# A change to a kernel

A Trainium2 kernel in raw Bass. Each change is traced through the code before it is run; then its result is given, and at the end why.

## The inputs

From the reference program:

~~~python
D_MODEL = 1024
BATCH = 1
SEQ = 512
DEPTH = 1
DEC_BATCH = 8
DEC_SEQ = 4
PAST_LEN = 4096
PAGE_SIZE = 128
MIX_DIM = D_MODEL
CONV_DIM = MIX_DIM // 2
CONV_HEADS = 8
CONV_WIDTH = 3
SSM_DIM = MIX_DIM - CONV_DIM
SSM_GROUP = 16
SSM_GROUPS = SSM_DIM // SSM_GROUP
SSM_STATE = 64
IN_DIM = 3 * CONV_DIM + SSM_DIM
N_EXPERT_GROUPS = 4
EXPERTS_PER_GROUP = 8
N_EXPERTS = N_EXPERT_GROUPS * EXPERTS_PER_GROUP
TOP_K = 2
D_EXPERT = D_MODEL // 4
N_MOD = 6
EPS = 1e-6
DT_MIN = 1e-3
DT_MAX = 1e-1
kernel_name = 'hymba_conv_s5_hmoe_adaln_step'
~~~

The reference program's inputs, by name, type and shape:

~~~text
x_prompt: float32 [1, 512, 1024]
x_sample: float32 [8, 4, 1024]
state_conv: float32 [1, 8, 2, 512]
state_ssm_re: float32 [1, 8, 32, 64]
state_ssm_im: float32 [1, 8, 32, 64]
c_prompt: float32 [1, 1024]
c_sample: float32 [8, 1024]
w_ada: float32 [1, 1024, 6144]
b_ada: float32 [1, 6144]
norm1_g: float32 [1, 1024]
norm2_g: float32 [1, 1024]
w_in: float32 [1, 1024, 2048]
conv_w: float32 [1, 3, 512]
lambda_re: float32 [1, 32, 64]
lambda_im: float32 [1, 32, 64]
log_dt: float32 [1, 32]
ssm_b_re: float32 [1, 32, 64, 16]
ssm_b_im: float32 [1, 32, 64, 16]
ssm_c_re: float32 [1, 32, 16, 64]
ssm_c_im: float32 [1, 32, 16, 64]
ssm_d: float32 [1, 512]
w_glu: float32 [1, 512, 512]
b_glu: float32 [1, 512]
out_norm_conv_g: float32 [1, 512]
out_norm_ssm_g: float32 [1, 512]
w_out: float32 [1, 1024, 1024]
w_router_group: float32 [1, 1024, 4]
b_router_group: float32 [1, 4]
w_router_expert: float32 [1, 4, 1024, 8]
b_router_expert: float32 [1, 4, 8]
w_expert_gate: float32 [1, 32, 1024, 256]
w_expert_up: float32 [1, 32, 1024, 256]
w_expert_down: float32 [1, 32, 256, 1024]
final_norm_g: float32 [1024]
~~~

## The kernel

This version passes the check below. Parts that the changes do not touch are left out, as marked.

~~~python
from contextlib import ExitStack
import math
import concourse.bass as bass
from concourse import mybir
F32 = mybir.dt.float32
BF16 = mybir.dt.bfloat16
I32 = mybir.dt.int32
ALU = mybir.AluOpType
ACT = mybir.ActivationFunctionType
AX_X = mybir.AxisListType.X
P = 128
D = 1024
KT = D // P
NP_TOK, NB, NS = 512, 8, 4
NS_TOK = NB * NS
TOK = NP_TOK + NS_TOK
HTOK = TOK // 2
HP = (HTOK, NP_TOK - HTOK)
TILES = [(0, 128), (128, 128), (256, 128), (384, 128), (512, 32)]
ROWS = 1 + NB
QC = 128
FT = 4
CH = 8
NC = NP_TOK // CH
YC = NB + NC
UC = YC + NB
GR, GH, ST = 32, 16, 64
NJ = GR // 2
# ... lines 29 to 37 left out
PAIRS = NE // 2
ROWS2 = 2 * CAP
# ... lines 40 to 75 stand in the diff
    jobs += [("ss", 0, "v")]
    jobs += [("gl", (m, h), "a") for m in range(FT) for h in range(2)]
    jobs += [("mc", (0, 0), "a"), ("mc", (0, 1), "a"), ("mc", (1, 0), "a"), ("ss", 1, "v"), ("m4", 0, "v")]
    for step in OUT_SEQ:
        kind, i = step[:2], int(step[2])
# ... lines 81 to 93 left out
def build(nc, t):
    ctx = ExitStack()
    with ctx:
        def sem(name):
            return ctx.enter_context(nc.semaphore(name))
        arena_start = -(-nc.sbuf_base // 32) * 32
        arena = ctx.enter_context(nc.sbuf_tensor("arena", [P, KB(207.5)], F32))
        banks = [ctx.enter_context(nc.psum_tensor(f"bank{b}", [P, 512], F32)) for b in range(8)]
        def at(k, *shape, rows=P, dt=F32):
            n = 1
            for s in shape:
                n *= s
            words = n if dt != BF16 else (n + 1) // 2
            v = arena[0:rows, KB(k):KB(k) + words]
            if dt != F32:
                v = v.bitcast(dt)
            if len(shape) == 1:
                return v
            names = "abcd"[:len(shape)]
            return v.rearrange(f"p ({' '.join(names)}) -> p {' '.join(names)}",
                               **{names[i]: shape[i] for i in range(1, len(shape))})
        def bc3(v, shape):
            for _ in range(len(shape) - v.ndim):
                v = v.unsqueeze(v.ndim)
            return v.to_broadcast(shape)
# ... lines 119 to 123 left out
                slot_at(116, 133, 124, 141), slot_at(149, 157, 165, 177), slot_at(181, 189, 197, 201)]
        w_p = [at(48, NJ, CH, GH), at(56, NJ, CH, GH)]
# ... lines 126 to 138 stand in the diff
        skip_t = at(114, GR, GH, rows=GH)
        skip = at(112, 8, FT, 7, rows=GH)
# ... lines 141 to 144 left out
        hT = at(116, KT, TOK)
        gates = at(116, 4, D)
        WT = [at(133, NJ, P), at(141, NJ, P)]
        gates_s = at(133, 4, D, rows=NS_TOK)
        CA = [at(149, NJ, CH + 1, GH), at(158, NJ, CH + 1, GH)]
        u_ph = at(167, FT, CH, UC)
        x1 = at(149, 5, D)
        par = at(177, 2560)
# ... lines 153 to 158 stand in the diff
        def tmp_at(*shape):
            return at(195, *shape)
        st_s, st_tmp = at(132, 2, NJ, NB), at(114, NJ, NB)
        junk_x = at(116, D)
        w_tmp = at(200, NJ, GH)
        S = [at(195, NJ, UC), at(200, NJ, UC)]
        sq = at(195.5, FT, TOK)
        sqc = at(105, FT, TOK)
        ident = at(205, P)
# ... lines 168 to 174 stand in the diff
        r8 = small[:, 352:368]
        st_p = small[:, 432:464].rearrange("p (r j) -> p r j", r=2)
        ms = small[:, 384:389]
# ... lines 178 to 193 left out
        lam = par_at(3, NJ)
        lr, li, ldt = lam[:, 0, :], lam[:, 1, :], lam[:, 2, :]
        bc = par_at(4, NJ * GH)
        b_in = [bc[:, r, :].rearrange("p (j h) -> p j h", h=GH) for r in range(2)]
        c_in = [bc[:, 2 + r, :].rearrange("p (j h) -> p j h", h=GH) for r in range(2)]
        bb = [par_at(NJ, GH), par_at(NJ, GH)]
        pw = [par_at(NJ, CH + 1), par_at(NJ, CH + 1)]
        dt_, k_, r_, ang, sin_h, den, am1, fr, fi = (par_at(NJ) for _ in range(9))
# ... lines 202 to 233 left out
        xT = at(169, KT, ROWS2)
# ... lines 235 to 239 left out
        junk = at(80, D)
        x1_back = [at(k, D) for k in (116, 120, 124, 133, 137)]
# ... lines 242 to 249 stand in the diff
        bank_free = {"a": sem("bank_free_act"), "v": sem("bank_free_dve")}
        dchain, achain, pchain = sem("dve_chain"), sem("act_chain"), sem("pool_chain")
# ... lines 252 to 258 stand in the diff
        T_zero, T_built = sem("T_zero"), sem("T_built")
        scan_done, states_ready, state_out = sem("scan_done"), sem("states_ready"), sem("state_out")
        cv_ready, conv_done = sem("cv_ready"), sem("conv_done")
        mod_row_ready, late_ready = sem("mod_row_ready"), sem("late_ready")
        gt2_in, fg_in, mod_stored = sem("gt2_in"), sem("fg_in"), sem("mod_stored")
# ... lines 264 to 281 left out
        idx_step, h0_in, hs_ready = sem("idx_step"), sem("h0_in"), sem("hs_ready")
# ... lines 283 to 293 left out
        mod_d = nc.dram_tensor("mod_rows", [ROWS, 4, D], F32, kind="Internal").ap()
# ... lines 295 to 297 left out
        def job(name, key=0):
            return JOB_OF[(name, key)]
        def bank(n):
            return banks[n % 8]
        def wait_full(eng, n):
            eng.wait_ge(bank_full, n + 1)
        def wait_emptied(eng, n):
            owner, count = emptied(n)
            eng.wait_ge(bank_free[owner], count)
# ... lines 307 to 312 left out
            return p * (16 * each * uses) + 16 * each * (k // NSLOT + 1)
        block = ctx.enter_context(nc.Block())
# ... lines 315 to 323 stand in the diff
            def quarters(dst, row, blocks, done):
                src = row.rearrange("r (c j n) -> r c j n", c=blocks, j=4)
                for j in range(4):
                    sp.dma_start(dst[32 * j:32 * (j + 1), :, :], src[0:1, :, j, :].partition_broadcast(32)).then_inc(done, 16)
            for kind, c, part, b, after in STREAM:
                if after is not None:
                    wait_full(sp, job(*after))
                kts = FT if kind == "glu" or part is not None else KT
                src = t["w_glu"] if kind == "glu" else t["w_" + kind][c]
# ... lines 333 to 342 stand in the diff
                s = k % NSLOT
                for h in range(2):
                    sp.dma_start(slot[s][h], t["w_exp"][k][:, 2048 * h:2048 * h + 2048].rearrange("p (k n) -> p k n", k=4)
                                 ).then_inc(in_full[s][h], 16)
            def load_down(k):
                s = k % NSLOT
                for h in range(2):
                    a = KT * 512 + D * h
                    sp.dma_start(slot[s][2 + h], t["w_exp"][k][:, a:a + D]).then_inc(down_full[s], 16)
            def load_rest(p):
                for k in range(NSLOT, NE):
                    sp.wait_ge(gu_done, count(p, (k - NSLOT) // 2 + 1))
                    load(k)
                sp.wait_ge(down_done, count(p, PAIRS - 1))
                sp.dma_start(at(116, 2, D), x1_d[0:2 * P, :].rearrange("(i p) d -> p i d", i=2)).then_inc(x1_landed, 16)
                for i, (t0, n) in enumerate(TILES):
                    if i >= 2:
                        sp.dma_start(x1_back[i][0:n, :], x1_d[t0:t0 + n, :]).then_inc(x1_landed, 16)
            wait_full(sp, job("YT", (3, 1)))
            sp.wait_ge(states_ready, 1)
            for k in (0, 1):
                load(k)
                load_down(k)
            wait_full(sp, job("gl", (FT - 1, 1)))
            load(2)
            wait_full(sp, job("mc", (3, 1)))
            load(3)
            wait_full(sp, job("ms", (3, 1)))
            load_down(2)
            load_down(3)
            sp.wait_ge(h2_ready, 5)
            sp.wait_ge(x1_stored, 16 * 5)
            load(4)
            load(5)
            for b in range(2):
                sp.wait_ge(gathered[b], 16)
            load_down(4)
            load_down(5)
            sp.wait_ge(h2_stored[0], 16 * 3)
            sp.wait_ge(h2_stored[1], 16 * 2)
# ... lines 383 to 385 left out
            sp.wait_ge(route_ready, 1)
            passes = sp.value_load(npass[0:1, 0:1], min_val=1, max_val=RANKS)
            with sp.If(passes > 1):
                with sp.Fori(1, passes) as p:
                    sp.wait_ge(pass_open, p + 1)
                    load(0)
                    load_down(0)
                    sp.wait_ge(x1_landed, p * 64)
# ... lines 394 to 397 left out
            def store_y(i):
                t0, n = TILES[i]
                sp.wait_ge(y_ready, i + 1)
                dst = t["y_prompt"][t0:t0 + n, :] if i < 4 else t["y_sample"]
                sp.dma_start(dst, x2[i][0:n, :]).then_inc(y_out, 16)
            sp.dma_start(gt2_p, mod_d[0:1, 3, :].partition_broadcast(P)).then_inc(gt2_in, 16)
            sp.dma_start(fg, t["final_g"]).then_inc(fg_in, 16)
            sp.wait_ge(x1_landed, passes * 64)
            for b in range(NB):
                sp.dma_start(gt2_s[NS * b:NS * (b + 1), :],
                             mod_d[1 + b:2 + b, 3, :].partition_broadcast(NS)).then_inc(gt2_in, 16)
            sp.wait_ge(pass_open, passes + 1)
            for i, (t0, n) in enumerate(TILES):
                sp.dma_start(y01[i][0:n], y_d[2 * t0:2 * (t0 + n), :].rearrange("(t k) d -> t k d", k=2)).then_inc(y_in[i], 16)
            for i in range(5):
                store_y(i)
            sp.wait_ge(y_out, 16 * 5)
        @block.gpsimd
        def _(pool):
            def link(ins):
                link.n += 1
                ins.then_inc(pchain, 1)
                pool.wait_ge(pchain, link.n)
# ... lines 421 to 484 left out
            for p, i in enumerate(ORDER):
# ... lines 486 to 491 left out
                pool.dma_start(h2_d[t0:t0 + n, :], h2[p % 2][0:n, :]).then_inc(h2_stored[p % 2], 16)
# ... lines 493 to 499 left out
            def gather(p, c):
# ... lines 501 to 503 left out
                pool.sem_inc(rows_go, 1)
# ... lines 505 to 508 left out
            def scatter(p, c):
                pool.wait_ge(ya_ready, count(p, c + 1))
                pool.wait_ge(yv_ready, count(p, c + 1))
                pool.sem_inc(rows_go, 1)
# ... lines 513 to 528 left out
        def _(act):
            def link(ins):
                link.n += 1
                ins.then_inc(achain, 1)
                act.wait_ge(achain, link.n)
            link.n = 0
            def done(ins):
                ins.then_inc(bank_free["a"], 1)
            act.wait_ge(c_loaded, 16)
            nc.scalar.activation(sil_e, cT, ACT.Exp, scale=-1.0).then_inc(silu_e, 1)
            act.wait_ge(small_set, 1)
            for i, (t0, n) in enumerate(TILES):
                act.wait_ge(x_in[i], 16)
                if i > 0:
# ... lines 543 to 554 stand in the diff
                n = job("xT", (i, 0))
                wait_full(act, n)
# ... lines 557 to 566 stand in the diff
                    n = job("zu", (f, h))
                    wait_full(act, n)
                    c0 = NB + h * (HTOK // CH)
                    ins = nc.scalar.activation(u_ph[:, f, :, c0:c0 + HP[h] // CH],
                                               bank(n)[:, 0:HP[h]].rearrange("p (c l) -> p l c", l=CH), ACT.Copy)
                    if h == 1:
                        src = bank(n)[:, HP[1]:HTOK].rearrange("p (b s) -> p s b", b=NB)
# ... lines 574 to 579 stand in the diff
                    wait_full(act, n)
                    done(nc.scalar.activation(WT[r][:, 4 * q:4 * q + 4, :].rearrange("p j n -> p (j n)"),
                                              bank(n)[:, :], ACT.Copy))
            for f in range(FT):
                for h in range(2):
                    n = job("U1", (f, h))
# ... lines 586 to 591 stand in the diff
                    n = job("G", (e, q))
                    wait_full(act, n)
                    done(nc.scalar.activation(g_sb[:, 8 * q + e:8 * q + 8:2, :],
                                              bank(n)[0:GH, :].rearrange("p (j n) -> p j n", j=4), ACT.Copy))
            for q in range(0, 8, 2):
                n = job("U2", q)
# ... lines 598 to 616 stand in the diff
            for q in range(4):
# ... lines 618 to 642 left out
            def conv_half(i, h):
# ... lines 644 to 648 left out
                done(nc.scalar.activation(mix_t[q % 4][0:rows, :], bank(n)[0:rows, :], ACT.Copy,
                                          scale=rstd_m[0:rows, i:i + 1]))
# ... lines 651 to 659 left out
            def square(i):
# ... lines 661 to 664 left out
                if p >= 2:
                    act.wait_ge(h2_stored[p % 2], 16 * (p // 2))
                    wait_full(act, job("hT", (ORDER[p - 2], 1)))
# ... lines 668 to 736 left out
        def _(dve):
            V = nc.vector
            def link(ins):
                link.n += 1
                ins.then_inc(dchain, 1)
                dve.wait_ge(dchain, link.n)
            link.n = 0
            def done(ins):
                done.n += 1
                ins.then_inc(bank_free["v"], 1)
                dve.wait_ge(bank_free["v"], done.n)
            done.n = 0
            def tt(out, a, b, op):
                link(V.tensor_tensor(out, a, b, op))
            def ts(out, a, s1, op0, s2=None, op1=None):
                if op1 is None:
                    link(V.tensor_scalar(out, a, s1, None, op0))
                else:
                    link(V.tensor_scalar(out, a, s1, s2, op0, op1))
            def stt(out, a, s, b, op0, op1):
                link(V.scalar_tensor_tensor(out=out, in0=a, scalar=s, in1=b, op0=op0, op1=op1))
            def cmul(o, a, b, tmp_, conj=False, neg_im=False):
                tt(o[0], a[0], b[0], ALU.mult)
                tt(tmp_, a[1], b[1], ALU.mult)
                tt(o[0], o[0], tmp_, ALU.add if conj else ALU.subtract)
                tt(o[1], a[0], b[1], ALU.mult)
                tt(tmp_, a[1], b[0], ALU.mult)
                if neg_im:
                    stt(o[1], o[1], -1.0, tmp_, ALU.mult, ALU.subtract)
                else:
                    tt(o[1], o[1], tmp_, ALU.subtract if conj else ALU.add)
            MAGIC = 1.5 * 2.0 ** 23
            def exp_exact(out, x, k, r, bits):
# ... lines 770 to 778 left out
                stt(out, out, 1.0, bits.bitcast(F32), ALU.add, ALU.mult)
            dve.wait_ge(silu_e, 1)
            ts(sil_e, sil_e, 1.0, ALU.add)
# ... lines 782 to 788 stand in the diff
            tt(x_, li, dt_, ALU.mult)
            ts(k_, x_, 1.0 / (2.0 * math.pi), ALU.mult, MAGIC, ALU.add)
# ... lines 791 to 793 left out
            V.tensor_scalar(ang, ang, 3.1415925, -3.1415925, ALU.min, ALU.max).then_inc(ang_ready, 1)
            def ada_rows(c):
                n = job("ada", c)
                wait_full(dve, n)
                done(V.tensor_tensor(mod_first[:, c, :], bank(n)[:, 0:QC], first_bias[:, c, :], ALU.add))
# ... lines 799 to 806 stand in the diff
            a = [pw[0][:, :, 1], pw[1][:, :, 1]]
            tt(a[0], mag, cos_a, ALU.mult)
# ... lines 809 to 840 stand in the diff
            link(V.reciprocal(den, den))
            ts(am1, a[0], -1.0, ALU.add)
# ... lines 843 to 872 stand in the diff
                cur = o
            link(V.memset(E[0][:, :, 0:1], 1.0))
            link(V.memset(E[1][:, :, 0:1], 0.0))
            have = 1
# ... lines 877 to 900 left out
            dve.sem_inc(scan_done, 1)
            dve.wait_ge(T_built, 16 * CH)
            link(V.memset(cv_p[:, :, 0:2], 0.0))
            wait_emptied(dve, job("zc", (FT - 1, 1)))
            samples = y_conv[:, :, NP_TOK:TOK].rearrange("p f (b s) -> p f b s", s=NS)
            for f in range(FT):
                for h in range(2):
# ... lines 908 to 912 left out
                    if h == 1:
                        link(ins)
                        ins = V.tensor_tensor(cv_s[:, f, :, 2:], bank(n)[:, HP[1]:HTOK].rearrange("p (b s) -> p b s", s=NS),
# ... lines 916 to 921 stand in the diff
                                 (samples[:, f], lambda k: cv_s[:, f, :, k:k + NS])):
                    ts(out, src(0), fvec[:, f, 4:5], ALU.mult)
# ... lines 924 to 926 left out
            wait_emptied(dve, job("ada", 11))
            tt(mod_late, mod_late, late_bias, ALU.add)
            stt(mod_late[:, 4:6, :], mod_late[:, 4:6, :], 1.0, g2_q, ALU.add, ALU.mult)
            dve.sem_inc(late_ready, 1)
# ... lines 931 to 936 left out
            dve.sem_inc(conv_done, 1)
            def sum_squares(v):
                tt(v[:, 0:2, :], v[:, 0:2, :], v[:, 2:4, :], ALU.add)
                tt(v[:, 0, :], v[:, 0, :], v[:, 1, :], ALU.add)
                dve.sem_inc(squares_summed, 1)
# ... lines 942 to 945 left out
            dve.sem_inc(states_ready, 1)
            dve.wait_ge(sqc_ready, 1)
            sum_squares(sqc)
            def mean_squares(which):
                n = job("ss", which)
                wait_full(dve, n)
                c0 = 5 * which
# ... lines 953 to 958 left out
            dve.sem_inc(yconv_ready, 1)
            wait_emptied(dve, job("gl", (FT - 1, 1)))
            tt(sg, sg, yT, ALU.mult)
            dve.sem_inc(ysm_ready, 1)
# ... lines 963 to 965 left out
            dve.sem_inc(ymix_ready, 1)
            sum_squares(sq)
            mean_squares(1)
            dve.sem_inc(msm_ready, 1)
# ... lines 970 to 1143 left out
            for i in range(5):
                for c in range(2):
                    V.tensor_scalar(dg[i][c], ident, wk[:, i, c:c + 1], None, ALU.mult).then_inc(dg_ready, 1)
            dve.wait_ge(gt2_in, 16 * (1 + NB))
            dve.wait_ge(fg_in, 16)
            def add_up(i):
# ... lines 1150 to 1153 left out
                for h in range(2):
                    src = banks[(2 * i + h) % 8][0:rows, :] if i < 4 else banks[0][rows * h:rows * (h + 1), :]
                    V.tensor_tensor(a_[:, 512 * h:512 * h + 512], src, gt[:, 512 * h:512 * h + 512], ALU.mult).then_inc(comb_free, 1)
# ... lines 1157 to 1169 left out
        def _(pe):
            mm = nc.tensor.matmul
            def fill(n, ins):
                ins.then_inc(bank_full, 1)
            def open_job(name, key=0):
                n = job(name, key)
                assert n == open_job.next
                open_job.next += 1
                if n >= 8:
                    wait_emptied(pe, n - 8)
                return n, bank(n)
            open_job.next = 0
            def block_at(kind, c=0, part=None):
                b, uses = BLOCK_OF[(kind, c, part)]
                pe.wait_ge(block_in[b], 16 * uses)
# ... lines 1185 to 1239 stand in the diff
                    n, bk = open_job("WT", (r, q))
                    for j in range(4):
# ... lines 1242 to 1254 stand in the diff
                for j in range(4):
                    for r in range(2):
# ... lines 1257 to 1264 left out
            for q in range(8):
                n, bk = open_job("U2", q)
# ... lines 1267 to 1272 left out
            for q in range(4):
                for r in range(2):
                    n, bk = open_job("S", (r, q))
                    for j in range(4):
                        for e in range(2):
# ... lines 1278 to 1283 stand in the diff
            pe.wait_ge(scan_done, 1)
            pe.wait_ge(T_built, 16 * CH)
# ... lines 1286 to 1302 left out
            for f in range(FT):
                for h in range(2):
                    n, bk = open_job("YT", (f, h))
# ... lines 1306 to 1309 left out
            def squares(which, src):
                n, bk = open_job("ss", which)
                pe.wait_ge(consts, 2)
# ... lines 1313 to 1318 left out
            for m in range(FT):
                for h in range(2):
                    n, bk = open_job("gl", (m, h))
# ... lines 1322 to 1327 left out
            def mixed(name, i, h):
                t0, rows = TILES[i]
                src, k0 = {"mc": (y_conv, 0), "ms": (sg, FT)}[name]
# ... lines 1331 to 1541 left out
~~~

## The check

Each version is built for the chip and then run in the instruction-level simulator with its race detector on. The run must end, and the outputs must be finite and agree with the reference within bounds. A version can fail by a data race, a semaphore race, a deadlock, NaN or inf, wrong values, a read of memory that it has not written, or a refusal by the build. The simulator fills memory that was never written with NaN and refuses most reads of bytes that still belong to an earlier tile.

## Change 1, to the kernel above

~~~diff
--- before.py
+++ after.py
@@ -40,36 +40,40 @@
 OOB = 4096.0
 def KB(k):
     return int(256 * k)
-STREAM = [("ada", 0, None, "b0", None), ("ada", 1, None, "b1", None), ("ada", 2, None, "h0", None), ("ada", 3, None, "late", None),
-          ("in", 0, None, "T", None), ("ada", 4, 0, "h0", ("ada", 2)), ("ada", 4, 1, "h1", ("ada", 2)),
-          ("in", 1, None, "b0", ("ada", 0)), ("in", 2, None, "b1", ("ada", 1)), ("ada", 5, 0, "h2", ("S", (1, 3))),
-          ("ada", 5, 1, "h0", ("ada", 4)), ("ada", 6, 0, "h1", ("ada", 4)), ("ada", 6, 1, "h2", ("ada", 5)),
-          ("ada", 7, 0, "h0", ("ada", 5)), ("ada", 7, 1, "h1", ("ada", 6)), ("ada", 8, 0, "h2", ("ada", 6)),
-          ("in", 3, None, "b0", ("zc", (3, 1))), ("ada", 8, 1, "h0", ("ada", 7)), ("ada", 9, 0, "h1", ("ada", 7)),
-          ("ada", 9, 1, "h2", ("ada", 8)), ("ada", 10, 0, "h0", ("ada", 8)), ("ada", 10, 1, "h1", ("ada", 9)),
-          ("ada", 11, 0, "h2", ("ada", 9)), ("ada", 11, 1, "h0", ("ada", 10)), ("out", 0, None, "b1", ("zv", (3, 1))),
-          ("glu", 0, None, "h0", ("ada", 11)), ("out", 1, None, "b0", ("zb", (3, 1)))]
+STREAM = [("ada", 2, None, "b0", None), ("ada", 3, None, "b1", None), ("in", 0, None, "T", None), ("ada", 0, None, "h0", None),
+          ("ada", 1, None, "late", None), ("in", 1, None, "b0", ("ada", 2)), ("in", 2, None, "b1", ("ada", 3)),
+          ("ada", 4, None, "h0", ("ada", 0)), ("ada", 5, None, "late", ("ada", 1)), ("ada", 6, None, "h0", ("ada", 4)),
+          ("ada", 7, 0, "h0", ("ada", 6)), ("ada", 7, 1, "h1", ("ada", 6)), ("ada", 8, 0, "h2", ("S", (1, 3))),
+          ("ada", 8, 1, "h0", ("ada", 7)), ("ada", 9, 0, "h1", ("ada", 7)), ("ada", 9, 1, "h2", ("ada", 8)),
+          ("ada", 10, 0, "h0", ("ada", 8)), ("ada", 10, 1, "h1", ("ada", 9)), ("ada", 11, 0, "h2", ("ada", 9)),
+          ("in", 3, None, "b0", ("zc", (3, 1))), ("ada", 11, 1, "h0", ("ada", 10)), ("glu", 0, None, "h1", ("ada", 10)),
+          ("out", 0, None, "b1", ("zv", (3, 1))), ("out", 1, None, "b0", ("zb", (3, 1)))]
 BUFS = ("b0", "b1", "h0", "h1", "h2", "T", "late")
 BLOCK_OF = {o[:3]: (o[3], sum(r[3] == o[3] for r in STREAM[:n + 1])) for n, o in enumerate(STREAM)}
 ORDER = [4, 0, 1, 2, 3]
 OUT_SEQ = ["ms00", "ms01", "mc11", "hT4", "mc20", "rl4", "ms10", "ms11", "mc21", "hT0", "mc30", "rl0", "ms20", "hT1",
            "ms21", "rl1", "mc31", "ms30", "ms31", "hT2", "rl2", "hT3", "rl3"]
 def bank_jobs():
-    jobs = [("ada", 0, "v")]
+    jobs = []
     for i in range(4):
         jobs += [("xT", (i, 0), "a"), ("xT", (i, 1), "v")]
-    jobs += [("xTs", 0, "v")]
-    jobs += [("ada", c, "v") for c in range(1, 4)] + [("modT", 0, "v")]
-    jobs += [("zu", (f, h), "a") for f in range(FT) for h in range(2)]
+        if i == 1:
+            jobs += [("ada", 2, "v")]
+    jobs += [("xTs", 0, "v"), ("ada", 3, "v"), ("scaleT", 0, "v")]
+    for f in range(FT):
+        jobs += [("zu", (f, 0), "a")] + [("shiftW", 0, "v")] * (f == 3) + [("zu", (f, 1), "a")]
+        jobs += [[("ada", 0, "v")], [("ada", 1, "v")], [("shiftT", 0, "v")], [("biasT", 0, "v")]][f]
+    jobs += [("ada", c, "a") for c in (4, 5)]
     jobs += [("WT", (r, q), "a") for r in range(2) for q in range(4)]
     jobs += [("U1", (f, h), "a") for f in range(FT) for h in range(2)]
+    jobs += [("ada", 6, "a")]
     jobs += [("G", (e, q), "a") for q in range(4) for e in range(2)]
     jobs += [("U2", q, "av"[q % 2]) for q in range(8)]
     jobs += [("S", (r, q), "v") for q in range(4) for r in range(2)]
     for f in range(FT):
-        jobs += [("zc", (f, h), "a") for h in range(2)] + [("ada", 4 + f, "a")]
+        jobs += [("zc", (f, h), "a") for h in range(2)] + [("ada", 7 + f, "a")]
     for f in range(FT):
-        jobs += [("zv", (f, h), "v") for h in range(2)] + [("ada", 8 + f, "a")]
+        jobs += [("zv", (f, h), "v") for h in range(2)] + [("ada", 11, "a")] * (f == 0)
     jobs += [("zb", (f, h), "v") for f in range(FT) for h in range(2)]
     jobs += [("Y", (q, e), "a") for q in range(4) for e in range(2)]
     jobs += [("YT", (f, h), "a") for f in range(FT) for h in range(2)]
@@ -126,13 +130,13 @@
         u_cm = at(48, GR, CH, GH, rows=UC)
         rot_a, rot_b = at(48, NJ, NC), at(52, NJ, NC)
         rot_w = [at(56, NJ, NC), at(60, NJ, NC)]
-        mod_late = at(133, 8, QC)
+        mod_late = at(74.5, 8, QC)
         y_cm = at(48, CH, GR, GH, rows=YC)
-        first_bias, g1_q = at(48, 4, QC), at(50, 2, QC)
+        first_bias, g1_q = at(192, 4, QC), at(194, 2, QC)
         X = [at(64, NJ, NB + 1 + NC), at(68.6875, NJ, NB + 1 + NC)]
         mix_t = [at(195.5 + 2 * n, 512) for n in range(4)]
         silT = at(73.5, KT, 32)
-        late_bias, g2_q = at(74.5, 8, QC), at(78.5, 2, QC)
+        late_bias, g2_q = at(133, 8, QC), at(145, 2, QC)
         T = at(80, GR, CH * GH)
         x_tok = at(96, 5, D)
         g_sb = at(96, GR, CH * GH, rows=GH)
@@ -153,6 +157,8 @@
         u_pk = at(177, GR, UC)
         sg = at(177, FT, TOK)
         mod_first = at(187, 4, QC)
+        scaleT, shiftT = at(189, KT, 32), at(190, KT, 32)
+        u_bias, u_biasT = at(191, QC), at(191.5, FT, 32)
         E = [at(187, NJ, NC), at(191, NJ, NC)]
         yT = at(187, FT, TOK)
         h2 = [at(187, D), at(191, D)]
@@ -168,7 +174,6 @@
         small = at(205.5, 512)
         fvec = small[:, 0:FT * 7].rearrange("p (f v) -> p f v", v=7)
         one = small[:, 28:29]
-        modT = small[:, 32:32 + 2 * KT * ROWS].rearrange("p (m r) -> p m r", r=ROWS)
         cT = small[:, 176:176 + KT * ROWS].rearrange("p (k r) -> p k r", r=ROWS)
         sil_e = small[:, 248:248 + KT * ROWS].rearrange("p (k r) -> p k r", r=ROWS)
         a4 = [small[:, 320:336], small[:, 336:352]]
@@ -242,8 +247,8 @@
         gt2_p, gt2_s, fg = at(141, D), at(149, D, rows=NS_TOK), at(153, D)
         dg = [[at(84 + i + c / 2, P) for c in range(2)] for i in range(5)]
         x_in = [sem(f"x_in{i}") for i in range(5)]
-        c_loaded, row_in = sem("c_loaded"), sem("row_in")
-        par_in, conv_in, wr_in, x_again = (sem(n) for n in ("par_in", "conv_in", "wr_in", "x_again"))
+        c_loaded, row_in, fvec_in = sem("c_loaded"), sem("row_in"), sem("fvec_in")
+        lam_in, par_in, conv_in, wr_in, x_again = (sem(n) for n in ("lam_in", "par_in", "conv_in", "wr_in", "x_again"))
         block_in = {b: sem(f"block_in_{b}") for b in BUFS}
         late_row_in = sem("late_row_in")
         bank_full = sem("bank_full")
@@ -252,7 +257,8 @@
         consts, small_set = sem("consts"), sem("small_set")
         silu_e, sil_ready = sem("silu_exp"), sem("sil_ready")
         ss_x, rstd_ready, xn_ready = sem("ss_x"), sem("rstd_ready"), sem("xn_ready")
-        h_act, h_dve = sem("h_act"), sem("h_dve")
+        h_act, h_dve, h_shifted = sem("h_act"), sem("h_dve"), sem("h_shifted")
+        u_row_ready, u_biased = sem("u_row_ready"), [sem("u_biased_act"), sem("u_biased_dve")]
         ang_ready, sin_ready = sem("ang_ready"), sem("sin_ready")
         bbar_ready, w_ready, ca_ready = sem("bbar_ready"), sem("w_ready"), sem("ca_ready")
         skip_in, g_ready = sem("skip_in"), sem("g_ready")
@@ -315,9 +321,7 @@
         @block.sync
         def _(sp):
             sp.dma_start(cT, t["cT"]).then_inc(c_loaded, 16)
-            for dst, src in ((lam, t["lam"]), (bc, t["bc"])):
-                sp.dma_start(dst, src).then_inc(par_in, 16)
-            sp.dma_start(fvec, t["fvec"]).then_inc(row_in, 16)
+            sp.dma_start(lam, t["lam"]).then_inc(lam_in, 16)
             for i, (t0, rows) in enumerate(TILES):
                 src = t["x_prompt"][t0:t0 + rows, :] if i < 4 else t["x_sample"]
                 sp.dma_start(x_tok[0:rows, i, :], src).then_inc(x_in[i], 16)
@@ -333,10 +337,13 @@
                 if part is not None:
                     src = src[:, FT * 512 * part:FT * 512 * (part + 1)]
                 sp.dma_start(block_buf[b][:, 0:kts, :], src.rearrange("p (k n) -> p k n", k=kts)).then_inc(block_in[b], 16)
-                if kind == "ada" and c == 0:
+                if kind == "ada" and c == 2:
                     quarters(first_bias, t["b_ada"][:, 0:4 * 512], 4, row_in)
                     quarters(g1_q, t["g1"], 2, row_in)
-                if kind == "in" and c == 1:
+                if kind == "in" and c == 0:
+                    sp.dma_start(bc, t["bc"]).then_inc(par_in, 16)
+                    sp.dma_start(fvec, t["fvec"]).then_inc(fvec_in, 16)
+                if kind == "ada" and c == 8 and part == 0:
                     quarters(late_bias, t["b_ada"][:, 4 * 512:12 * 512], 8, late_row_in)
                     quarters(g2_q, t["g2"], 2, late_row_in)
             def load(k):
@@ -543,12 +550,11 @@
                     act.wait_ge(ss_x, i)
                 nc.scalar.activation(junk_x[0:n, :], x_tok[0:n, i, :], ACT.Square,
                                      accum_out=ms[0:n, i:i + 1]).then_inc(ss_x, 1)
+            act.wait_ge(ang_ready, 1)
+            nc.scalar.activation(sin_a, ang, ACT.Sin).then_inc(sin_ready, 1)
+            nc.scalar.activation(sin_h, ang, ACT.Sin, scale=0.5).then_inc(sin_ready, 1)
             act.wait_ge(rstd_ready, 1)
             for i, (t0, n) in enumerate(TILES):
-                if i == 2:
-                    act.wait_ge(ang_ready, 1)
-                    nc.scalar.activation(sin_a, ang, ACT.Sin).then_inc(sin_ready, 1)
-                    nc.scalar.activation(sin_h, ang, ACT.Sin, scale=0.5).then_inc(sin_ready, 1)
                 nc.scalar.activation(x_tok[0:n, i, :], x_tok[0:n, i, :], ACT.Copy,
                                      scale=rstd[0:n, i:i + 1]).then_inc(xn_ready, 1)
             for i in range(4):
@@ -557,10 +563,9 @@
                 done(nc.scalar.activation(hT[:, 0:4, P * i:P * (i + 1)], bank(n)[:, :].rearrange("p (k n) -> p k n", k=4), ACT.Copy))
             wait_emptied(act, job("xT", (3, 0)))
             wait_emptied(act, job("xT", (3, 1)))
-            wait_emptied(act, job("modT"))
+            wait_emptied(act, job("scaleT"))
             for k in range(0, KT, 2):
-                nc.scalar.activation(hT[:, k, 0:NP_TOK], hT[:, k, 0:NP_TOK], ACT.Identity, bias=modT[:, k, 0:1],
-                                     scale=modT[:, KT + k, 0:1]).then_inc(h_act, 1)
+                nc.scalar.activation(hT[:, k, 0:NP_TOK], hT[:, k, 0:NP_TOK], ACT.Copy, scale=scaleT[:, k, 0:1]).then_inc(h_act, 1)
             act.wait_ge(consts, 3)
             for f in range(FT):
                 for h in range(2):
@@ -574,6 +579,16 @@
                         nc.scalar.activation(u_ph[:, f, 0:NS, 0:NB], src, ACT.Copy)
                         ins = nc.scalar.activation(u_ph[:, f, CH - NS:CH, YC:UC], src, ACT.Copy)
                     done(ins)
+            def ada_late(c):
+                n = job("ada", c)
+                wait_full(act, n)
+                done(nc.scalar.activation(mod_late[:, c - 4, :], bank(n)[:, 0:QC], ACT.Copy))
+            wait_emptied(act, job("biasT"))
+            for f in range(FT):
+                nc.scalar.activation(u_ph[:, f, :, NB:YC], u_ph[:, f, :, NB:YC], ACT.Identity,
+                                     bias=u_biasT[:, f, 0:1]).then_inc(u_biased[0], 1)
+            ada_late(4)
+            ada_late(5)
             for r in range(2):
                 for q in range(4):
                     n = job("WT", (r, q))
@@ -586,6 +601,7 @@
                     wait_full(act, n)
                     done(nc.scalar.activation(u_cm[:, 8 * f:8 * f + 8, 4 * h:4 * h + 4, :],
                                               bank(n)[0:UC, :].rearrange("p (l g h) -> p g l h", l=4, g=8), ACT.Copy))
+            ada_late(6)
             wait_emptied(act, job("xTs"))
             for q in range(4):
                 for e in range(2):
@@ -598,19 +614,14 @@
                 wait_full(act, n)
                 done(nc.scalar.activation(u_pk[:, 4 * q:4 * q + 4, :],
                                           bank(n)[:, 0:4 * UC].rearrange("p (g c) -> p g c", g=4), ACT.Copy))
-            def ada_late(c):
-                n = job("ada", c)
-                wait_full(act, n)
-                done(nc.scalar.activation(mod_late[:, c - 4, :], bank(n)[:, 0:QC], ACT.Copy))
             act.wait_ge(T_built, 16 * CH)
             for f in range(FT):
                 for h in range(2):
                     n = job("zc", (f, h))
                     wait_full(act, n)
                     done(nc.scalar.activation(y_conv[:, f, HTOK * h:HTOK * (h + 1)], bank(n)[:, 0:HTOK], ACT.Copy))
-                ada_late(4 + f)
-            for f in range(FT):
-                ada_late(8 + f)
+                ada_late(7 + f)
+            ada_late(11)
             act.wait_ge(conv_done, 1)
             act.wait_ge(state_out, 16 * 3)
             nc.scalar.activation(sqc, y_conv, ACT.Square).then_inc(sqc_ready, 1)
@@ -782,7 +793,7 @@
             link(V.reciprocal(sil_e, sil_e))
             link(V.memset(silT, 0.0))
             V.tensor_tensor(silT[:, :, 0:ROWS], sil_e, cT, ALU.mult).then_inc(sil_ready, 1)
-            dve.wait_ge(par_in, 16 * 2)
+            dve.wait_ge(lam_in, 16)
             exp_exact(dt_, ldt, k_, r_, bits_)
             tt(x_, lr, dt_, ALU.mult)
             exp_exact(mag, x_, k_, r_, bits_)
@@ -799,8 +810,10 @@
                 if c >= 2:
                     stt(mod_first[:, c, :], mod_first[:, c, :], 1.0, g1_q[:, c - 2, :], ALU.add, ALU.mult)
                 dve.sem_inc(mod_row_ready, 1)
-            dve.wait_ge(row_in, 16 * 9)
-            ada_rows(0)
+            def x_turned(i):
+                n = job("xT", (i, 1))
+                wait_full(dve, n)
+                done(V.tensor_copy(hT[:, 4:8, P * i:P * (i + 1)], bank(n)[:, :].rearrange("p (k n) -> p k n", k=4)))
             dve.wait_ge(sin_ready, 2)
             tt(cos_a, sin_h, sin_h, ALU.mult)
             ts(cos_a, cos_a, -2.0, ALU.mult, 1.0, ALU.add)
@@ -809,32 +822,34 @@
             tt(a[1], mag, sin_a, ALU.mult)
             link(V.memset(pw[0][:, :, 0:1], 1.0))
             link(V.memset(pw[1][:, :, 0:1], 0.0))
-            for have in (1, 2, 4):
+            def powers(have):
                 top = [bc3(pw[r][:, :, have], [P, NJ, have]) for r in range(2)]
                 cmul([pw[r][:, :, have + 1:2 * have + 1] for r in range(2)], top,
                      [pw[r][:, :, 1:have + 1] for r in range(2)], tmp_at(NJ, have))
-            for r in range(2):
-                link(V.tensor_copy(a4[r], pw[r][:, :, 4]))
-            for i in range(4):
-                n = job("xT", (i, 1))
-                wait_full(dve, n)
-                done(V.tensor_copy(hT[:, 4:8, P * i:P * (i + 1)], bank(n)[:, :].rearrange("p (k n) -> p k n", k=4)))
-            for c in range(1, 4):
-                ada_rows(c)
-            n = job("modT")
+            powers(1)
+            x_turned(0)
+            x_turned(1)
+            dve.wait_ge(row_in, 16 * 8)
+            ada_rows(2)
+            x_turned(2)
+            x_turned(3)
+            ada_rows(3)
+            n = job("scaleT")
             wait_full(dve, n)
-            done(V.tensor_copy(modT, bank(n)[:, :].rearrange("p (m r) -> p m r", r=32)[:, :, 0:ROWS]))
+            done(V.tensor_copy(scaleT, bank(n)[:, 0:KT * 32].rearrange("p (m r) -> p m r", r=32)))
             wait_emptied(dve, job("xT", (3, 0)))
             for k in range(1, KT, 2):
-                V.tensor_scalar(hT[:, k, 0:NP_TOK], hT[:, k, 0:NP_TOK], modT[:, KT + k, 0:1], modT[:, k, 0:1],
-                                ALU.mult, ALU.add).then_inc(h_dve, 1)
+                V.tensor_scalar(hT[:, k, 0:NP_TOK], hT[:, k, 0:NP_TOK], scaleT[:, k, 0:1], None, ALU.mult).then_inc(h_dve, 1)
             n = job("xTs")
             wait_full(dve, n)
             hs = hT[:, :, NP_TOK:TOK].rearrange("p k (b s) -> p k b s", s=NS)
             ps = bank(n)[:, 0:KT * NS_TOK].rearrange("p (k b s) -> p k b s", k=KT, b=NB)
-            done(V.tensor_tensor(hs, ps, modT[:, KT:2 * KT, 1:ROWS].unsqueeze(3).to_broadcast([P, KT, NB, NS]), ALU.mult))
-            tt(hs, hs, modT[:, 0:KT, 1:ROWS].unsqueeze(3).to_broadcast([P, KT, NB, NS]), ALU.add)
+            done(V.tensor_tensor(hs, ps, scaleT[:, :, 1:ROWS].unsqueeze(3).to_broadcast([P, KT, NB, NS]), ALU.mult))
             dve.sem_inc(hs_ready, 1)
+            powers(2)
+            powers(4)
+            for r in range(2):
+                link(V.tensor_copy(a4[r], pw[r][:, :, 4]))
             tt(den, lr, lr, ALU.mult)
             tt(x_, li, li, ALU.mult)
             tt(den, den, x_, ALU.add)
@@ -843,30 +858,65 @@
             cmul([fr, fi], [lr, li], [am1, a[1]], x_, conj=True)
             tt(fr, fr, den, ALU.mult)
             tt(fi, fi, den, ALU.mult)
+            dve.wait_ge(par_in, 16)
             cmul(bb, [bc3(fr, [P, NJ, GH]), bc3(fi, [P, NJ, GH])], b_in, tmp_at(NJ, GH))
-            cmul([w for w in w_p],
-                 [bc3(pw[r][:, :, CH - 1::-1], [P, NJ, CH, GH]) for r in range(2)],
-                 [bb[r].unsqueeze(2).to_broadcast([P, NJ, CH, GH]) for r in range(2)], tmp_at(NJ, CH, GH))
+            ada_rows(0)
+            pw_r = [bc3(pw[r][:, :, CH - 1::-1], [P, NJ, CH, GH]) for r in range(2)]
+            bb_r = [bb[r].unsqueeze(2).to_broadcast([P, NJ, CH, GH]) for r in range(2)]
+            w_t = tmp_at(NJ, CH, GH)
+            tt(w_p[0], pw_r[0], bb_r[0], ALU.mult)
+            tt(w_t, pw_r[1], bb_r[1], ALU.mult)
+            tt(w_p[0], w_p[0], w_t, ALU.subtract)
+            ada_rows(1)
+            tt(w_p[1], pw_r[0], bb_r[1], ALU.mult)
+            tt(w_t, pw_r[1], bb_r[0], ALU.mult)
+            n = job("shiftT")
+            wait_full(dve, n)
+            done(V.tensor_copy(shiftT, bank(n)[:, 0:KT * 32].rearrange("p (m r) -> p m r", r=32)))
+            tt(w_p[1], w_p[1], w_t, ALU.add)
             dve.sem_inc(w_ready, 1)
-            cmul(CA, [bc3(pw[r], [P, NJ, CH + 1, GH]) for r in range(2)],
-                 [c_in[r].unsqueeze(2).to_broadcast([P, NJ, CH + 1, GH]) for r in range(2)], tmp_at(NJ, CH + 1, GH), neg_im=True)
+            ca_p = [bc3(pw[r], [P, NJ, CH + 1, GH]) for r in range(2)]
+            ca_c = [c_in[r].unsqueeze(2).to_broadcast([P, NJ, CH + 1, GH]) for r in range(2)]
+            ca_t = tmp_at(NJ, CH + 1, GH)
+            tt(CA[0], ca_p[0], ca_c[0], ALU.mult)
+            tt(ca_t, ca_p[1], ca_c[1], ALU.mult)
+            n = job("shiftW")
+            wait_full(dve, n)
+            done(V.tensor_copy(u_bias, bank(n)[:, 0:QC]))
+            dve.sem_inc(u_row_ready, 1)
+            tt(CA[0], CA[0], ca_t, ALU.subtract)
+            n = job("biasT")
+            wait_full(dve, n)
+            done(V.tensor_copy(u_biasT, bank(n)[:, 0:QC].rearrange("p (f r) -> p f r", r=32)))
+            wait_emptied(dve, job("zu", (FT - 1, 1)))
+            for l0, c0 in ((0, 0), (CH - NS, YC)):
+                us = u_ph[:, :, l0:l0 + NS, c0:c0 + NB]
+                tt(us, us, u_biasT[:, :, 1:ROWS].unsqueeze(2).to_broadcast([P, FT, NS, NB]), ALU.add)
+            dve.sem_inc(u_biased[1], 1)
+            tt(CA[1], ca_p[0], ca_c[1], ALU.mult)
+            tt(ca_t, ca_p[1], ca_c[0], ALU.mult)
+            stt(CA[1], CA[1], -1.0, ca_t, ALU.mult, ALU.subtract)
             dve.sem_inc(ca_ready, 1)
+            for k in range(KT):
+                ts(hT[:, k, 0:NP_TOK], hT[:, k, 0:NP_TOK], shiftT[:, k, 0:1], ALU.add)
+            tt(hs, hs, shiftT[:, :, 1:ROWS].unsqueeze(3).to_broadcast([P, KT, NB, NS]), ALU.add)
+            dve.sem_inc(h_shifted, 1)
+            dve.wait_ge(skip_in, 16)
+            for f in range(FT):
+                tt(skip_t[:, 8 * f:8 * f + 8, :], ident[0:GH, 0:GH].unsqueeze(1).to_broadcast([GH, 8, GH]),
+                   skip[:, :, f, 0:1].to_broadcast([GH, 8, GH]), ALU.mult)
             for q in range(1, 8, 2):
                 n = job("U2", q)
                 wait_full(dve, n)
                 done(V.tensor_copy(u_pk[:, 4 * q:4 * q + 4, :], bank(n)[:, 0:4 * UC].rearrange("p (g c) -> p g c", g=4)))
+            wait_emptied(dve, job("G", (1, 3)))
+            tt(g_sb[:, :, 0:GH], g_sb[:, :, 0:GH], skip_t, ALU.add)
+            dve.sem_inc(g_ready, 1)
             for q in range(4):
                 for r in range(2):
                     n = job("S", (r, q))
                     wait_full(dve, n)
                     done(V.tensor_copy(S[r][:, 4 * q:4 * q + 4, :], bank(n)[:, 0:4 * UC].rearrange("p (j c) -> p j c", j=4)))
-            dve.wait_ge(skip_in, 16)
-            for f in range(FT):
-                tt(skip_t[:, 8 * f:8 * f + 8, :], ident[0:GH, 0:GH].unsqueeze(1).to_broadcast([GH, 8, GH]),
-                   skip[:, :, f, 0:1].to_broadcast([GH, 8, GH]), ALU.mult)
-            wait_emptied(dve, job("G", (1, 3)))
-            tt(g_sb[:, :, 0:GH], g_sb[:, :, 0:GH], skip_t, ALU.add)
-            dve.sem_inc(g_ready, 1)
             cur = [cos_a, sin_a]
             for o in (ph[0], ph[1], ph[0]):
                 cmul(o, cur, cur, x_)
@@ -916,6 +966,7 @@
                                               samples[:, f], ALU.mult)
                     done(ins)
             dve.wait_ge(conv_in, 16)
+            dve.wait_ge(fvec_in, 16)
             dve.sem_inc(cv_ready, 1)
             for f in range(FT):
                 for out, src in ((y_conv[:, f, 0:NP_TOK], lambda k: cv_p[:, f, k:k + NP_TOK]),
@@ -1185,55 +1236,88 @@
                 return block_buf[b]
             def ada(c):
                 n, bk = open_job("ada", c)
-                if c < 4:
-                    w = block_at("ada", c)
+                whole = ("ada", c, None) in BLOCK_OF
                 for k in range(KT):
-                    if c >= 4 and k % FT == 0:
+                    if whole and k == 0:
+                        w = block_at("ada", c)
+                    elif not whole and k % FT == 0:
                         w = block_at("ada", c, k // FT)
-                    kk = k if c < 4 else k % FT
+                    kk = k if whole else k % FT
                     for j in range(4):
                         ins = mm(bk[32 * j:32 * (j + 1), 0:QC], silT[:, k, :], w[:, kk, QC * j:QC * (j + 1)],
                                  start=(k == 0), stop=(k == KT - 1))
                 fill(n, ins)
+            def project_run(c, name, f, h):
+                w = block_at("in", c)
+                n, bk = open_job(name, (f, h))
+                if h == 1:
+                    pe.wait_ge(hs_ready, 1)
+                for k in range(KT):
+                    if c == 0 and f == 0 and h == 0:
+                        pe.wait_ge(h_dve if k % 2 else h_act, k // 2 + 1)
+                    ins = mm(bk[:, 0:HTOK], w[:, k, P * f:P * (f + 1)], hT[:, k, HTOK * h:HTOK * (h + 1)],
+                             start=(k == 0), stop=(k == KT - 1))
+                fill(n, ins)
             def project(c, name):
-                w = block_at("in", c)
                 for f in range(FT):
                     for h in range(2):
-                        n, bk = open_job(name, (f, h))
-                        if h == 1:
-                            pe.wait_ge(hs_ready, 1)
-                        for k in range(KT):
-                            if c == 0 and f == 0 and h == 0:
-                                pe.wait_ge(h_dve if k % 2 else h_act, k // 2 + 1)
-                            ins = mm(bk[:, 0:HTOK], w[:, k, P * f:P * (f + 1)], hT[:, k, HTOK * h:HTOK * (h + 1)],
-                                     start=(k == 0), stop=(k == KT - 1))
-                        fill(n, ins)
-                    if c in (1, 2):
-                        ada(4 * c + f)
-            pe.wait_ge(sil_ready, 1)
-            ada(0)
-            pe.wait_ge(consts, 1)
-            for i in range(4):
+                        project_run(c, name, f, h)
+                    if c == 1:
+                        ada(7 + f)
+                    if c == 2 and f == 0:
+                        ada(11)
+            def turn_x(i):
                 pe.wait_ge(xn_ready, i + 1)
                 for h in range(2):
                     n, bk = open_job("xT", (i, h))
                     for k in range(4):
                         ins = nc.tensor.transpose(bk[:, P * k:P * (k + 1)], x_tok[:, i, P * (4 * h + k):P * (4 * h + k + 1)], ident)
                     fill(n, ins)
+            def turn_rows(name, chunks):
+                n, bk = open_job(name)
+                for j, c in enumerate(chunks):
+                    ins = nc.tensor.transpose(bk[:, P * j:P * (j + 1)], mod_first[:, c, :], ident)
+                fill(n, ins)
+            def shift_products():
+                w = block_at("in", 0)
+                n, bk = open_job("shiftW")
+                wait_emptied(pe, job("shiftT"))
+                for k in range(KT):
+                    for f in range(FT):
+                        ins = mm(bk[32 * f:32 * (f + 1), 0:QC], shiftT[:, k, :], w[:, k, P * f:P * (f + 1)],
+                                 start=(k == 0), stop=(k == KT - 1))
+                fill(n, ins)
+            pe.wait_ge(consts, 1)
+            turn_x(0)
+            turn_x(1)
+            pe.wait_ge(sil_ready, 1)
+            ada(2)
+            turn_x(2)
+            turn_x(3)
             pe.wait_ge(xn_ready, 5)
             n, bk = open_job("xTs")
             for k in range(KT):
                 ins = nc.tensor.transpose(bk[:, NS_TOK * k:NS_TOK * (k + 1)], x_tok[0:NS_TOK, 4, P * k:P * (k + 1)],
                                           ident[0:NS_TOK, 0:NS_TOK])
             fill(n, ins)
-            for c in range(1, 4):
-                ada(c)
-            pe.wait_ge(mod_row_ready, 4)
-            n, bk = open_job("modT")
-            for c in range(4):
-                ins = nc.tensor.transpose(bk[:, P * c:P * (c + 1)], mod_first[:, c, :], ident)
-            fill(n, ins)
-            project(0, "zu")
+            ada(3)
+            pe.wait_ge(mod_row_ready, 2)
+            turn_rows("scaleT", (2, 3))
+            for f in range(FT):
+                project_run(0, "zu", f, 0)
+                if f == 3:
+                    shift_products()
+                project_run(0, "zu", f, 1)
+                if f < 2:
+                    ada(f)
+                if f == 2:
+                    pe.wait_ge(mod_row_ready, 4)
+                    turn_rows("shiftT", (0, 1))
+            n, bk = open_job("biasT")
+            pe.wait_ge(u_row_ready, 1)
+            fill(n, nc.tensor.transpose(bk[:, 0:QC], u_bias, ident))
+            ada(4)
+            ada(5)
             pe.wait_ge(w_ready, 1)
             for r in range(2):
                 for q in range(4):
@@ -1242,13 +1326,15 @@
                         ins = nc.tensor.transpose(bk[:, P * j:P * (j + 1)],
                                                   w_p[r][:, 4 * q + j].rearrange("p l h -> p (l h)"), ident)
                     fill(n, ins)
-            wait_emptied(pe, job("zu", (FT - 1, 1)))
+            pe.wait_ge(u_biased[1], 1)
             for f in range(FT):
+                pe.wait_ge(u_biased[0], f + 1)
                 for h in range(2):
                     n, bk = open_job("U1", (f, h))
                     for l in range(4):
                         ins = nc.tensor.transpose(bk[0:UC, P * l:P * (l + 1)], u_ph[:, f, 4 * h + l, :], ident)
                     fill(n, ins)
+            ada(6)
             pe.wait_ge(ca_ready, 1)
             for q in range(4):
                 opened = [open_job("G", (e, q)) for e in range(2)]
@@ -1278,6 +1364,7 @@
                             ins = mm(bk[ST * e:ST * (e + 1), UC * j:UC * (j + 1)], WT[r][:, 4 * q + j, ST * e:ST * (e + 1)],
                                      u_pk[:, 2 * (4 * q + j) + e, :], start=True, stop=True)
                     fill(n, ins)
+            pe.wait_ge(h_shifted, 1)
             project(1, "zc")
             project(2, "zv")
             project(3, "zb")
~~~

### Trace

1. Hunks in order.
- STREAM and `bank_jobs`: new load order (ada 2, 3 first; ada 0, 1, 4, 5, 6 as whole blocks in h0/late), new jobs scaleT, shiftT, shiftW, biasT; modT removed.
- Layout: `mod_late` to 74.5, `late_bias`/`g2_q` to 133/145, `first_bias`/`g1_q` to 192/194; new scaleT 189, shiftT 190, u_bias 191, u_biasT 191.5.
- Semaphores: new fvec_in, lam_in, h_shifted, u_row_ready, u_biased (two).
- SP: lam, bc and fvec loads split; bias rows follow ada 2 and ada 8.
- ScalarE: Sin moved earlier, hT scaled only, u_ph biased in place, ada 4 to 6 copied early.
- VectorE: powers split, scale/shift separated, u_biasT added to sample columns, hT shifted later, skip work before S.
- TensorE: `project_run`, `turn_rows`, `shift_products`, biasT, waits on u_biased and h_shifted.

2. Job numbers: xT(0,0)=0 to xT(1,1)=3, ada2=4, xT(2,0)=5 to xT(3,1)=8, xTs=9, ada3=10, scaleT=11, zu(0,·)=12,13, ada0=14, zu(1,·)=15,16, ada1=17, zu(2,·)=18,19, shiftT=20, zu(3,0)=21, shiftW=22, zu(3,1)=23, biasT=24, ada4=25, ada5=26, WT=27..34. TensorE opens them in this order, so `assert n == open_job.next` holds over this range.

3. VectorE empties ada3 and scaleT before xTs, while the list puts xTs first. Can a count of 6 for xTs be met by ada3? If `emptied` counts plainly, yes. The first TensorE user is job 17, and job 13 already ran `pe.wait_ge(hs_ready, 1)`, which follows the xTs evacuation. For ScalarE, `wait_emptied(act, job("scaleT"))` then needs 8, met only at the xTs evacuation, which needs nothing from h_act. Both are safe; the body of `emptied` is left out.

4. Layout sums. X[1] runs from 68.6875 to 73.25, silT 73.5 to 74.5, mod_late 74.5 to 78.5. par ends at 187, mod_first 187 to 189, scaleT to 190, shiftT to 191, u_bias to 191.5, u_biasT to 192, first_bias to 194, g1_q to 195, and `tmp_at` starts at 195. No printed overlap while these are live. E at 187 comes later, in the scan. The addresses of h0, h2 and late are left out.

5. Loads. `quarters(first_bias...)` and `quarters(g1_q...)` give 4 + 4 DMAs, matching `dve.wait_ge(row_in, 16 * 8)`. lam has its own semaphore, as do bc and fvec, with waits 16 each. h0 reuse: ada 4 after ada 0, ada 6 after ada 4, ada 7 in both halves after ada 6. Each reuse of h0, h1 and late names its previous reader. late_bias lands at 133 only after SP has waited for `("S", (1, 3))`, the last reader of WT there.

6. Rows. ada puts chunk j of width 128 on partitions 32j; transposing mod_first 0 and 1 gives column 32·(4c+j)+r, so `shiftT[:, k, r]` is right. shiftW writes quadrant f from `w[:, k, P*f:...]`; its transpose gives u_biasT[p, f, r]. Each quadrant has its own start flag at k==0; the Trainium skill's PSUM page keeps such quadrants independent. Adding the shift product after the projection is the same sum.

7. Circular waits around shiftT. TensorE needs mod_row_ready 4, given by VectorE's ada_rows(2), (3), (0), (1). `shift_products` waits for shiftT emptied (v count 11), and VectorE empties it before waiting for shiftW. Act's zu copies do not wait on VectorE there. No cycle.

8. hT shift. VectorE's `ts(hT[:, k, 0:NP_TOK], ...)` rewrites columns read by zu, and even k were written by ScalarE. `wait_emptied(dve, job("zu", (FT - 1, 1)))` stands earlier on VectorE, and TensorE had waited for h_act and h_dve before zu(0,0). project(1) waits h_shifted. Ordered.

9. u_ph bias on ScalarE. Writer: `nc.scalar.activation(u_ph[:, f, :, c0:...], bank(n)..., ACT.Copy)`, announced by `done(ins)`, which increments bank_free["a"] but does not wait. Reader and rewriter: `nc.scalar.activation(u_ph[:, f, :, NB:YC], u_ph[:, f, :, NB:YC], ACT.Identity, ...)`. The only wait between is `wait_emptied(act, job("biasT"))`, on bank_free["v"]. Does that wait imply the copies landed?

10. Run it by hand. biasT is emptied by VectorE after TensorE fills it. Opening job 24 made TensorE wait for job 16 emptied, so zu(0,0) to zu(1,1) (a counts 5 to 8) are covered; f=0 and f=1 are ordered. For f=2 the writers are jobs 18 and 19, for f=3 jobs 21 and 23. u_row_ready comes from VectorE after shiftW, whose opening waited for job 14. VectorE's own wait on zu(3,1) is placed after `done(V.tensor_copy(u_biasT, ...))`, so biasT's increment does not carry it. Nothing before the f=2 and f=3 biases waits for those copies.

11. Does ScalarE program order close it? The skill's PSUM page calls the queue strict FIFO, but that is issue order; the VectorE page measures same-engine read-after-write without a semaphore as stale when the two are consecutive, and includes a ScalarE accumulator output used as the next op's scale. The kernel itself spends `wait_emptied(act, job("xT", (3, 0)))` on ScalarE's own copies before rereading hT, and `act.wait_ge(ss_x, i)` before rewriting junk_x. The u_ph rewrite has no such line. The addresses truly meet: zu(3,1) writes columns 42 to 71 of u_ph[:, 3], and the bias reads 8 to 71. This is a read after write and a write after write with no semaphore, on every schedule.

12. Remaining places. VectorE's sample columns 0:8 and 72:80 are disjoint from 8:72 and follow its wait on zu(3,1). U1 waits both u_biased semaphores before transposing. ada(5) leaves late before WT is produced on TensorE. g_sb plus skip_t follows `wait_emptied(dve, job("G", (1, 3)))`; skip_t at 114 lies in x_tok's tail, last read by xTs, already full. No second fault shows.

13. Weighing: values, space and circular waits close on the printed lines. The unordered in-place bias of u_ph for f=2 and f=3 does not. With a race detector that the kernel's own self-waits suggest treats same-engine pipelining as unordered, the forecast is a data race there. What remains open is whether the detector accepts ScalarE queue order.

Verdict before the run: it fails with a data race (chance of passing: 24 in 100).

### Result

The version failed with a data race.

~~~text
RaceCondition: Single-core race (core 0)
READ(arena) without proper synchronization with prior op WRITE(arena) which is Activation instruction #30, but this READ is only synchronized with Activation instructions through #29.
Prior Instruction I-885 : ACT Activation wait:S[bank_full]>=19 out=[dt.float32@arena_set+44040:[[53120, 128], [80, 8], [1, 34]]] in=[dt.float32@bank2_set:[[512, 128], [1, 8], [8, 34]], 0, 1, 0] func=ActivationFunctionType.Copy  update:S[bank_free_act]++1
Current Instruction I-899 : ACT Activation out=[dt.float32@arena_set+44040:[[53120, 128], [80, 8], [1, 64]]] in=[dt.float32@arena_set+44040:[[53120, 128], [80, 8], [1, 64]], dt.float32@arena_set+49088:[[53120, 128], [1, 1]], 1, 0] func=ActivationFunctionType.Identity  update:S[u_biased_act]++1
~~~

## Trying a fix

Steps 9 to 11 found this. The writer waiting for bank_full>=19 is zu(2,0), job 18; offset 44040 is u_ph[:, 2] from column 8, reread by I-899. ScalarE must wait for its own zu copies through (3,1), which covers f=2 and f=3 alike.

~~~diff
--- before.py
+++ after.py
@@ -584,4 +584,5 @@
                 wait_full(act, n)
                 done(nc.scalar.activation(mod_late[:, c - 4, :], bank(n)[:, 0:QC], ACT.Copy))
+            wait_emptied(act, job("zu", (FT - 1, 1)))
             wait_emptied(act, job("biasT"))
             for f in range(FT):
~~~

All eight zu copies have issued their increments before the added wait, so bank_free["a"] can reach its count without the biases, and every u_ph column is then ordered. No space or count changes. The remaining risk is a second fault hidden by the early stop, most likely in the moved loads, whose block addresses are left out. The trace's checks of the rest make passing likely. Chance of passing: 80 in 100.

The patched version failed with a data race.

~~~text
RaceCondition: Single-core race (core 0)
WRITE(arena) without proper synchronization with prior op READ(arena) that updates mod_stored to 16, but this WRITE only waited on mod_stored >= 0. Both are SDMA packets (numbered per (queue, engine) ring, over the whole run, in the order their producers registered them): prior is packets on SWDGE queue 0 (qPoolDynamic) engines 0,1,2,3,4,5,6,7,8 (#15 on engine 0); current is packets on HWDGE queue of SP (qSPDynamicHW) engines 0,1,2,3,4,5,6,7,8,9,10,11,12,13,14,15 (#49 on engine 0): different DMA queues, and nothing but a waited semaphore orders packets across queues. Remedy: wait the earlier D [cut]
[cut]
~~~

### A second try, on top of the first

The first fault is gone; the run now shows another that it hid. The prior READ, on the GpSimd queue, raises mod_stored to 16; it is likely the store of mod_late to mod_d. The current WRITE is #49 on SP's queue, likely an expert load, as the first pair waits only for job YT (3,1) and states_ready; slot 0 to 2 addresses are left out and the message is cut. The change's `mod_late = at(74.5, 8, QC)` set it off: the version at 133 passed. ScalarE needs 74.5, since ada 4 to 6 are copied while WT fills 133 to 149. The repair must move only the stored rows back. VectorE's bias add can write them over late_bias at 133, because WT is dead there; a wait on mod_stored would need an unprinted count.

~~~diff
--- before.py
+++ after.py
@@ -131,5 +131,5 @@
         rot_a, rot_b = at(48, NJ, NC), at(52, NJ, NC)
         rot_w = [at(56, NJ, NC), at(60, NJ, NC)]
-        mod_late = at(74.5, 8, QC)
+        mod_late, late_raw = at(133, 8, QC), at(74.5, 8, QC)
         y_cm = at(48, CH, GR, GH, rows=YC)
         first_bias, g1_q = at(192, 4, QC), at(194, 2, QC)
@@ -583,5 +583,5 @@
                 n = job("ada", c)
                 wait_full(act, n)
-                done(nc.scalar.activation(mod_late[:, c - 4, :], bank(n)[:, 0:QC], ACT.Copy))
+                done(nc.scalar.activation(late_raw[:, c - 4, :], bank(n)[:, 0:QC], ACT.Copy))
             wait_emptied(act, job("zu", (FT - 1, 1)))
             wait_emptied(act, job("biasT"))
@@ -978,5 +978,5 @@
             dve.wait_ge(late_row_in, 16 * 8)
             wait_emptied(dve, job("ada", 11))
-            tt(mod_late, mod_late, late_bias, ALU.add)
+            tt(mod_late, late_raw, late_bias, ALU.add)
             stt(mod_late[:, 4:6, :], mod_late[:, 4:6, :], 1.0, g2_q, ALU.add, ALU.mult)
             dve.sem_inc(late_ready, 1)
~~~

The raw rows at 74.5 are last read by VectorE's add, before states_ready releases the expert loads. The stored rows return to 133 to 137, where the original kernel stored them. The add writes exactly over its own operand, as other adds here do, and g2_q at 145 stays clear. No count changes. Left-out uses of mod_late and a third hidden race remain risks, but the old placement speaks for passing. Chance of passing: 84 in 100.

The patched version passed the check.

The check found no race in it; the patched version was not run on a chip. Both faults are cured. The single wait through `zu` (3, 1) also holds the biases of f=0 and f=1, which were already ordered, and the raw rows now need a place of their own. Blaming the `mod_late` store and an expert load was a guess at left-out lines. "ada 4 to 6 are copied while WT fills" is loose: ada 4 and 5 are copied before WT, ada 6 after it.

## Why change 1 failed

The rule comes from the first message: issue order on ScalarE does not count as synchronization between two activations. The waits between the pair reach too short: the `bank_full` waits of jobs 19, 21 and 23 reach no further than job 15. Before the change no printed line rewrote `u_ph` in place.

For a chip the Trainium skill's VectorE page supports the hazard for consecutive instructions, and says one intervening DVE op removed it. Here other activations lie between the pair, and no version was run on a chip, so whether harm would follow there stays open.

The second message gives the second rule: between different DMA queues only a waited semaphore orders packets, a write after a read included. Before the change 74.5 held `late_bias`, which VectorE had read before `states_ready`, and the stored rows lay at 133. There the printed loads came later, behind `mc` (3, 1), which likely follows the store through the gates.

The trace in hindsight. The forecast was right. Steps 9 to 11 decided it. Step 10 is exact: job 24 covers job 16, a counts 5 to 8, so f=0 and f=1 are ordered and f=2 is first to fail. Step 11's example is `zu` (3, 1), columns 42 to 71; the reported pair is `zu` (2, 0), columns 8 to 41, one that step 10 had named. Step 9's "only wait between" is too narrow for this pair, but its conclusion stands. The doubt left in step 13, whether the detector accepts ScalarE queue order, is settled: it does not.

Step 12's "No second fault shows" missed one, and so did step 13 where it counts space as closed: the second run met a race between two DMA queues. Step 4 compared 74.5 with its printed neighbours but not with the DMAs that SP writes later, whose slot addresses are partly left out. The patched version passed once the stored rows were back at 133 and only the raw rows stayed at 74.5. Step 3 rested partly on the left-out body of `emptied`; no run contradicted it.

To carry over. When a change adds an in-place pass over a buffer that earlier instructions of the same engine wrote, check for a wait on a completion count that covers those writes, for an explicit drain of that engine in between, or for a wait on another engine's counter that really reaches back to them. When it moves a buffer that a DMA reads, check that every later DMA into the new place from another queue follows that read's completion, by a wait on it or on a step that itself waited for it.
